# A change to a kernel

A Trainium2 kernel in Tile for eight cores. Each change is traced through the code before it is run; then its result is given, and at the end why.

## The inputs

From the reference program:

~~~python
D_MODEL = 1024
BATCH = 1
SEQ = 1024
DEPTH = 2
N_MIXERS = 4
PLE_DIM = 256
D_FF = 4 * D_MODEL
NORM_EPS = 1e-6
A_HEADS = 8
A_DV = D_MODEL // A_HEADS
A_DQK = A_DV // 2
A_CHUNK = 128
A_SPLITS = (A_HEADS * A_DQK, A_HEADS * A_DQK, D_MODEL, D_MODEL, A_HEADS, A_HEADS)
B_HEADS = 8
B_DK = 128
B_DV = D_MODEL // B_HEADS
B_FDIM = B_HEADS * B_DK
B_CHUNK = 16
B_SPLITS = (B_FDIM, B_FDIM, D_MODEL, D_MODEL)
C_HALF = 2 * D_MODEL
C_GROUPS = 8
C_GROUP_W = C_HALF // C_GROUPS
C_CHUNK = 128
D_RNN = D_MODEL
D_BLOCK_W = 256
D_BLOCKS = D_RNN // D_BLOCK_W
D_CONV = 4
RG_C = 8.0
kernel_name = 'hybrid_mlstm_hgrn2_gmlp_rglru_trunk'
~~~

The reference program's inputs, by name, type and shape, before any split over the cores:

~~~text
x: bfloat16 [1, 1024, 1024]
p: bfloat16 [2, 1, 1024, 256]
norm_gains: bfloat16 [2, 5, 1024]
mlp_w_up: bfloat16 [2, 1024, 4096]
mlp_w_down: bfloat16 [2, 4096, 1024]
ple_w_up: bfloat16 [2, 256, 1024]
ple_w_gate: bfloat16 [2, 1024, 1024]
a_w_in: bfloat16 [1, 1024, 3088]
a_ig_bias: bfloat16 [1, 8]
a_fg_bias: bfloat16 [1, 8]
a_head_gain: bfloat16 [1, 8, 128]
a_w_out: bfloat16 [1, 1024, 1024]
b_w_in: bfloat16 [1, 1024, 4096]
b_lower_bound: bfloat16 [2, 1024]
b_head_gain: bfloat16 [1, 8, 128]
b_w_out: bfloat16 [1, 1024, 1024]
c_w_in: bfloat16 [0, 1024, 4096]
c_ln_gain: bfloat16 [0, 2048]
c_ln_bias: bfloat16 [0, 2048]
c_spatial_w: bfloat16 [0, 8, 128, 128]
c_spatial_b: bfloat16 [0, 8, 128]
c_w_out: bfloat16 [0, 2048, 1024]
d_w_in: bfloat16 [0, 1024, 2048]
d_conv_w: bfloat16 [0, 4, 1024]
d_conv_b: bfloat16 [0, 1024]
d_w_a: bfloat16 [0, 4, 256, 256]
d_b_a: bfloat16 [0, 1024]
d_w_x: bfloat16 [0, 4, 256, 256]
d_b_x: bfloat16 [0, 1024]
d_lambda: bfloat16 [0, 1024]
d_w_out: bfloat16 [0, 1024, 1024]
~~~

## The kernel

This version passes the check below. Parts that the changes do not touch are left out, as marked.

~~~python
import numpy as np
import ml_dtypes
import concourse.bass as bass
import concourse.tile as tile
from concourse import mybir
from concourse.kernels.custom_comms.mesh import tile_mesh_allgather_device
from concourse.libnrt import PhysicalAddress, get_dma_mask_from_physical, logical_to_physical_core_id
AF = mybir.ActivationFunctionType
OP = mybir.AluOpType
AX = mybir.AxisListType
BF = mybir.dt.bfloat16
F32 = mybir.dt.float32
ALL = ("core_a", "core_b", "hbm")
EPS = 1e-6
RG = [list(range(8))]
def input_shard_spec():
    return {
        "x": (None, ALL, None),
        "p": (None, None, ALL, None),
        "mlp_w_up": (None, None, "hbm"),
        "mlp_w_down": (None, "hbm", None),
    }
# ... lines 23 to 48 left out
def _rank_table():
    t = np.zeros((8, 128, 24), np.float32)
    for c in range(8):
        t[c, :, c] = 1.0
        for j in range(8):
            t[c, :, 8 + j] = 0.0 if j < c else -1e30
            t[c, :, 16 + j] = 1.0 if j < c else 0.0
    return t
def kernel(tc, ins, outs):
    nc = tc.nc
    out = outs[0]
    V, S, G, PE = nc.vector, nc.scalar, nc.gpsimd, nc.tensor
# ... lines 61 to 78 left out
    with ctx:
        cp = ctx.enter_context(tc.sbuf_pool(name="cp", bufs=1))
        ap_ = ctx.enter_context(tc.sbuf_pool(name="ap", bufs=1))
        wp = ctx.enter_context(tc.sbuf_pool(name="wp", bufs=7))
        pp = ctx.enter_context(tc.psum_pool(name="pp", bufs=7))
        pd = ctx.enter_context(tc.psum_pool(name="pd", bufs=1))
        def bank(dtype=F32, name="bk"):
            n = 512 if dtype == F32 else 1024
            return pp.tile([128, n], dtype, name=name, tag="bk")
        def act(shape, dtype, tag, bufs=1):
            return ap_.tile(shape, dtype, name=tag, tag=tag, bufs=bufs)
        def mm(out_, lhsT, rhs, start, stop, skip=False):
            return PE.matmul(out_, lhsT, rhs, start=start, stop=stop, skip_group_check=skip)
        from concourse.mybir import DependencyInfo, DependencyClass, DependencyReason
        c_a = cp.tile([128, 384], BF, name="c_a")
        S.dma_start(out=c_a[:], in_=cadram[:, :])
        blb = cp.tile([2, 1024], BF, name="blb")
        S.dma_start(out=blb[:], in_=ins["b_lower_bound"][:, :])
# ... lines 97 to 99 left out
        gr = cp.tile([80, 128], BF, name="gr")
        hr = cp.tile([16, 128], BF, name="hr")
        nc.sync.dma_start(out=gr[:], in_=ins["norm_gains"][:, :, :].rearrange("l n (k c) -> (l n k) c", c=128))
        ident, maskneg = c_a[:, 0:128], c_a[:, 128:256]
        c_b = cp.tile([128, cB.shape[1]], BF, name="c_b")
        lm, lu = c_b[:, 0:1024], c_b[:, 1024:1152]
        low = c_b[:, 1152:1408].rearrange("p (l t) -> p l t", l=4)
        c8 = cp.tile([8, f8.shape[1]], F32, name="c8")
        id8, ones8 = c8[:, 0:8], c8[:, 8:136]
        cb8 = cp.tile([8, b8c.shape[1]], BF, name="cb8")
        delta_t = cb8[:, 0:1024].rearrange("p (h t) -> p h t", h=8)
        selhp_t = cb8[:, 1024:1536].rearrange("p (h t) -> p h t", h=4)
        S.dma_start(out=hr[0:8, :], in_=ins["a_head_gain"][0])
        S.dma_start(out=hr[8:16, :], in_=ins["b_head_gain"][0])
        gb = cp.tile([8, 2], BF, name="gb")
        S.dma_start(out=gb[:, 0:1], in_=ins["a_ig_bias"][0:1, :].rearrange("a h -> h a"))
        S.dma_start(out=gb[:, 1:2], in_=ins["a_fg_bias"][0:1, :].rearrange("a h -> h a"))
        G.dma_start(out=c8[:], in_=f8dram[:, :])
        G.dma_start(out=cb8[:], in_=b8dram[:, :])
        rk = cp.tile([128, 24], F32, name="rk")
        G.dma_start(out=rk[:], in_=rkdram[bass.ds(pid, 1), :, :].rearrange("a p c -> (a p) c"))
# ... lines 121 to 123 left out
        LIM = 4
        def wdma(out_, in_):
            d = nc.sync.dma_start(out=out_, in_=in_)
            if len(wq) >= LIM:
                tc.add_manual_dep(d.ins, wq[-LIM].name, DependencyInfo(DependencyClass.Sync, DependencyReason.DATA), reason="dma window")
            wq.append(d.ins)
        def slab_cols(w, c0, n=512):
            t = wp.tile([128, 4096], BF, name="w", tag="w")
            v = t[:, 0 : 8 * n].rearrange("p (k n) -> p k n", k=8)
            src = w.rearrange("(k p) n -> p k n", p=128)
            for k in range(0, 8, 2):
                wdma(v[:, k : k + 2], src[:, k : k + 2, c0 : c0 + n])
            return v
        def slab_rows(w, r0, nk=4):
            t = wp.tile([128, 4096], BF, name="w", tag="w")
            v = t[:, 0 : nk * 1024].rearrange("p (k n) -> p k n", k=nk)
            src = w[r0 : r0 + nk * 128, :].rearrange("(k p) n -> p k n", p=128)
            for k in range(nk):
                wdma(v[:, k : k + 1], src[:, k : k + 1])
            return v
        ones = cp.tile([128, 128], BF, name="ones")
        V.memset(ones[:], 1.0)
        epsc = cp.tile([128, 2], F32, name="epsc")
        V.memset(epsc[:, 0:1], EPS)
        V.memset(epsc[:, 1:2], EPS * EPS**0.5)
        wz = cp.tile([128, 512], BF, name="wz")
        V.memset(wz[:], 0.0)
        dmy = pd.tile([128, 512], F32, name="dmy", tag="dmy")
        def warm(n, src):
            for _ in range(n):
                PE.matmul(dmy[:, 0 : src.shape[-1]], ones[:], src, start=True, stop=True, skip_group_check=True)
        hT = act([128, 8, 128], F32, "hT")
# ... lines 156 to 158 left out
        gT = cp.tile([128, 96], F32, name="gT")
# ... lines 160 to 163 left out
        gprod = cp.tile([128, 48], F32, name="gprod")
        NEXT = {(0, 1): (0, 2), (0, 4): (1, 0), (1, 1): (1, 2)}
# ... lines 166 to 170 left out
        def gain(l, n):
            return gT[:, (l * 5 + n) * 8 : (l * 5 + n) * 8 + 8]
        def after(a, b):
            tc.add_manual_dep(a.ins, b.ins.name, DependencyInfo(DependencyClass.NoSync, DependencyReason.DATA), reason="order")
        def bc(ap2, n):
            return ap2.unsqueeze(2).to_broadcast([ap2.shape[0], ap2.shape[1], n])
        def bm(ap2, m):
            return ap2.unsqueeze(1).to_broadcast([ap2.shape[0], m, ap2.shape[1]])
        def sumsq(sq3, nk, out_):
            for k in range(nk):
                mm(out_, ones[:], sq3[:, k], k == 0, k == nk - 1)
        def rsq(out_, in_, scale, bias, tmp):
            if bias is None:
                S.activation(tmp, in_, AF.Ln, scale=scale)
            else:
                S.activation(tmp, in_, AF.Ln, bias=bias, scale=scale)
            S.activation(out_, tmp, AF.Exp, scale=-0.5)
        def hsq(want_rt, src=None):
            sq = act([128, 8, 128], BF, "sqh")
            for a in (0, 4):
                S.activation(sq[:, a : a + 4], (hT if src is None else src)[:, a : a + 4], AF.Square)
            ss = bank(name="ss")
            sumsq(sq, 8, ss[:, 0:128])
            if want_rt:
                for k in range(8):
                    mm(ss[:, 128:129], sq[:, k], ones[:, 0:1], k == 0, k == 7)
            return ss
        def rnorm(ss, want_rt=True):
            t1 = act([128, 129], F32, "rbt")
            r = act([128, 129], F32, "rb")
            S.activation(t1[:], ss[:, 0:129], AF.Ln, bias=epsc[:, 0:1], scale=1.0 / 1024)
            S.activation(r[:], t1[:], AF.Exp, scale=-0.5)
            return r[:, 0:128], r[:, 128:129]
        def proj_T(hg, slab, bk, j0=0, halves=(0, 1), ms=range(4)):
            for half in halves:
                for m in ms:
                    for k in range(4 * half, 4 * half + 4):
                        mm(bk[:, m * 128 : (m + 1) * 128], slab[:, k, (j0 + m) * 128 : (j0 + m + 1) * 128], hg[:, k],
                           k == 0 and m == 0, k == 7 and m == 3, skip=True)
        def proj_tok(hg, slab, bk, n=512):
            for k in range(8):
                mm(bk[:, 0:n], hg[:, k], slab[:, k, 0:n], k == 0, k == 7)
        def v4(b):
            return b[:].rearrange("p (m t) -> p m t", m=4)
        def hgold(l, n, behind=None):
            g = act([128, 8, 128], BF, "hgold")
            nxt = NEXT.get((l, n))
            for a in (0, 4):
                if nxt is None:
                    g_ = G.tensor_copy(g[:, a : a + 4], hT[:, a : a + 4])
                else:
                    g_ = G.tensor_tensor(g[:, a : a + 4], hT[:, a : a + 4], bc(gain(*nxt)[:, a : a + 4], 128), OP.mult)
                if behind is not None:
                    after(g_, behind)
            return g
        def finish(l, n, old, yg, ygg, ss, mk_yg=None, q2=None):
            t1 = act([128, 128], F32, "pnt")
            r = act([128, 128], BF, "pnr")
# ... lines 229 to 252 left out
            return hg
        def postnorm(bks, l, n, old, q2=None, fill=None):
            gg = gpo.get((l, n))
            sq = act([128, 8, 128], BF, "sqh")
# ... lines 257 to 259 left out
            def view(b, a0, a1):
                return b[:, 0 : (a1 - a0) * 128].rearrange("p (m t) -> p m t", m=a1 - a0)
# ... lines 262 to 269 left out
            def mk_yg(i):
                return [V.tensor_tensor(yg[:, a0:a1], view(b, a0, a1), bc(gain(l, n)[:, a0:a1], 128), OP.mult)
                        for b, a0, a1 in bks if a0 // 4 == i]
            return finish(l, n, old, yg, ygg, ss, mk_yg if gg is not None else None, q2)
        def sigmoid_steps(e, out_):
            V.tensor_scalar(e, e, 1e18, None, OP.min)
            S.activation(e, e, AF.Ln, bias=1.0)
            S.activation(out_, e, AF.Exp, scale=-1.0)
        def pair_swap(dst, src):
            with tc.collective(replica_groups=RG, shared_outs=[dst], sems=1, alternate_barrier_sems=True) as tcc:
                for arm in tc.SwitchCoreId([mybir.EngineType.Pool], n=256):
                    me = arm.logical
                    peer = logical_to_physical_core_id(me - me % 8 + (me % 8 ^ 1), arm.node_id_4, trn_type="TRN2")
                    pa = PhysicalAddress.from_phys(peer)
                    tcc.remote_dma(dst, src, remote_sem=tcc.sems[0], pid=pa.pnc, routing_id=pa.rid,
                                   dma_engine_mask=get_dma_mask_from_physical(arm.pa.phys, peer))
                tcc.wait_inc(tcc.sems[0], 16, acquire=[dst])
        mlp_mark = []
        def mlp(l, hg, late=None):
# ... lines 289 to 294 left out
            for o, j in ((0, 0), (0, 1), (1, 0), (1, 1), (0, 2), (1, 2), (0, 3), (1, 3)):
# ... lines 296 to 298 left out
                S.activation(rl[:], bk[:], AF.Relu)
                if o == 0 and j == 1:
                    old = act([128, 2, 8, 64], BF, "hgold")
                    for t in range(2):
                        G.tensor_copy(old[:, t], hT[:, :, 64 * t : 64 * t + 64])
                    ss = hsq(False)
                    q2 = act([128, 128], F32, "q2")
                    S.activation(q2[:], ss[:, 0:128], AF.Square, bias=epsc[:, 1:2], scale=EPS**0.5 / 1024)
                mlp_mark.append(V.tensor_tensor(fT[:, o, 4 * j : 4 * j + 4].rearrange("p a t -> p (a t)"), rl[:], rl[:], OP.mult).ins)
            sd = [slab_rows(wd, 512 * j) for j in range(4)]
            if late is not None:
                late()
            pb = act([128, 8, 128], BF, "yT")
            for i in range(2):
                bk = bank(name="dn")
                for k in range(16):
                    for m in range(4):
                        c = (4 * i + m) * 128
                        mm(bk[:, m * 128 : m * 128 + 128], sd[k // 4][:, k % 4, c : c + 128], fT[:, 1, k],
                           k == 0 and m == 0, k == 15 and m == 3, skip=True)
                (S.copy if i == 0 else V.tensor_copy)(pb[:, 4 * i : 4 * i + 4], v4(bk))
            pin = act([128, 8, 128], BF, "b3")
            pair_swap(pin[:], pb[:])
            return old, q2, pin, sd, fT
        def ple_pre(l, done):
            pps = bank(BF, "pps")
            for k in range(2):
                PE.transpose(pps[:, k * 128 : (k + 1) * 128], pt[l][:, k * 128 : (k + 1) * 128], ident)
            pT = act([128, 2, 128], BF, "pT")
            S.copy(pT[:].rearrange("p a t -> p (a t)"), pps[:, 0:256])
            sl = slab_rows(ins["ple_w_up"][l], 0, 2)
            pu = act([128, 2, 8, 64], BF, "pu")
            pug = act([128, 2, 8, 64], BF, "pug")
            pugg = act([128, 2, 8, 64], BF, "pugg") if (l, 4) in gpo else pug
            bks = []
            for i in range(2):
# ... lines 335 to 338 left out
                        mm(bk[:, m * 128 : (m + 1) * 128], sl[:, k, (4 * i + m) * 128 : (4 * i + m + 1) * 128], pT[:, k], k == 0, k == 1)
            def evac():
                for i, bk in enumerate(bks):
                    sl_ = slice(4 * i, 4 * i + 4)
                    src = bk[:].rearrange("p (m t c) -> p m t c", m=4, t=2)
                    def dst(x):
                        return x[:].rearrange("p t m c -> p m t c")[:, sl_]
                    def gb4(g_):
                        return g_[:, sl_].unsqueeze(2).unsqueeze(3).to_broadcast([128, 4, 2, 64])
                    S.copy(dst(pu), src)
                    V.tensor_tensor(dst(pug), src, gb4(gain(l, 4)), OP.mult)
                    if (l, 4) in gpo:
                        V.tensor_tensor(dst(pugg), src, gb4(gpo[(l, 4)]), OP.mult)
                return pu, pug, pugg
            done.append(evac)
        def ple(l, st, pus):
            old3, q2, pin, sd, fT = st
            pu, pug, pugg = pus
            th = [slice(0, 64), slice(64, 128)]
            def sp(tag):
                return act([128, 2, 8, 64], BF, tag)
            sq3, yg3, hb = sp("sqh"), sp("yg"), sp("hg")
            ss3 = bank(name="ss3")
            n0, n1, nr_ = act([128, 128], F32, "pn0"), act([128, 128], F32, "pnt"), act([128, 128], BF, "pnr")
            if l == 0:
                old, sqo = sp("b1"), sp("b6")
            def c4(bk, n=8):
                return bk[:, 0 : n * 64].rearrange("p (m t) -> p m t", m=n)
            def dn_mm(bk, t, a0, a1, ks):
                for k in ks:
                    for m in range(a0, a1):
                        mm(bk[:, (m - a0) * 64 : (m - a0) * 64 + 64], sd[k // 4][:, k % 4, m * 128 : (m + 1) * 128], fT[:, 0, k, th[t]],
                           k == 0 and m == a0, False, skip=True)
            def dn_end(bk, t, a0, a1):
                mm(c4(bk, a1 - a0), ident, pin[:, a0:a1, th[t]], False, True, skip=True)
                src = c4(bk, a1 - a0)
                S.activation(sq3[:, t, a0:a1], src, AF.Square)
                V.tensor_tensor(yg3[:, t, a0:a1], src, bc(gain(l, 3)[:, a0:a1], 64), OP.mult)
            def n_sum(t):
                for k in range(8):
                    mm(ss3[:, th[t]], ones[:], sq3[:, t, k], k == 0, k == 7)
            def n_r(t):
                V.scalar_tensor_tensor(n0[:, th[t]], ss3[:, th[t]], 1.0 / 1024, q2[:, th[t]], OP.mult, OP.add)
                rsq(nr_[:, th[t]], n0[:, th[t]], 1.0, None, n1[:, th[t]])
            def n_hb(t, between=None):
                V.tensor_tensor(yg3[:, t], yg3[:, t], bm(nr_[:, th[t]], 8), OP.mult)
                if between is not None:
                    between()
                V.tensor_tensor(hb[:, t], old3[:, t], yg3[:, t], OP.add)
            def n_hT(t):
                if l == 0:
                    h_ = hT[:, :, th[t]]
                    V.tensor_tensor(h_, h_, yg3[:, t], OP.add)
                    G.tensor_tensor(old[:, t], h_, bc(gain(*NEXT[(0, 4)]), 64), OP.mult)
                    G.tensor_tensor(sqo[:, t], h_, h_, OP.mult)
            dA = bank(name="dn")
            dn_mm(dA, 0, 0, 8, range(16))
            dn_end(dA, 0, 0, 8)
            dB = bank(name="dn")
            dn_mm(dB, 1, 0, 6, range(5))
            n_sum(0)
            n_r(0)
            n_hb(0)
            n_hT(0)
            dn_mm(dB, 1, 0, 6, range(5, 16))
            dn_end(dB, 1, 0, 6)
            dB = bank(name="dn")
            dn_mm(dB, 1, 6, 8, range(16))
            dn_end(dB, 1, 6, 8)
            sl = [slab_cols(ins["ple_w_gate"][l], 512 * i) for i in range(2)]
            sg, sq, yg, z = sp("og"), sp("sqh"), sp("yg"), sp("yT")
            gts = {}
            fl = "p a t -> p (a t)"
            A0, A1, B0, B1 = (0, 0), (0, 1), (1, 0), (1, 1)
            def gate(p, ks=range(8)):
                t, i = p
                if p not in gts:
                    gts[p] = bank(name="gt")
                for k in ks:
                    for m in range(4):
                        mm(gts[p][:, m * 64 : m * 64 + 64], sl[i][:, k, m * 128 : m * 128 + 128], hb[:, t, k],
                           k == 0 and m == 0, k == 7 and m == 3, skip=True)
            def pc(x, p):
                return x[:, p[0], 4 * p[1] : 4 * p[1] + 4]
            def sig(p, step):
                s_ = pc(sg, p)
                if step == 0:
                    S.activation(s_.rearrange(fl), gts[p][:, 0:256], AF.Exp, scale=-1.0)
                elif step == 1:
                    V.tensor_scalar(s_, s_, 1e18, None, OP.min)
                else:
                    S.activation(s_, s_, AF.Ln if step == 2 else AF.Exp, bias=1.0 if step == 2 else 0.0, scale=1.0 if step == 2 else -1.0)
            def prod(p):
                V.tensor_tensor(pc(z, p), pc(sg, p), pc(pu, p), OP.mult)
                V.tensor_tensor(pc(sq, p), pc(z, p), pc(z, p), OP.mult)
            gate(A0, range(3))
            n_sum(1)
            n_r(1)
            gate(A0, range(3, 8))
            sig(A0, 0)
            n_hb(1, lambda: sig(A0, 1))
            gate(A1)
            sig(A1, 0)
            sig(A0, 2)
            sig(A1, 1)
            n_hT(1)
            sig(A0, 3)
            sig(A1, 2)
            prod(A0)
            sig(A1, 3)
            gate(B0)
            gate(B1, range(6))
            ss = bank(name="ssy")
            lr = act([128, 129], F32, "rbt")
            rbf = act([128, 128], BF, "pn2")
            def ysum(t):
                for k in range(8):
                    mm(ss[:, th[t]], ones[:], sq[:, t, k], k == 0 and t == 0, k == 7, skip=True)
            def y_r(t, end=0, between=None):
                S.activation(lr[:, 64 * t : 64 * t + 64 + end], ss[:, 64 * t : 64 * t + 64 + end], AF.Ln, bias=epsc[:, 0:1], scale=1.0 / 1024)
                if between is not None:
                    between()
                S.activation(rbf[:, th[t]], lr[:, th[t]], AF.Exp, scale=-0.5)
            def scaled_y(dst, src, t):
                V.tensor_tensor(dst[:, t], sg[:, t], src[:, t], OP.mult)
            def times_r(x, t, ks=slice(0, 8)):
                V.tensor_tensor(x[:, t, ks], x[:, t, ks], bm(rbf[:, th[t]], ks.stop - ks.start), OP.mult)
            if l == 1:
                fb = [[bank(name="fb") for _ in range(2)] for _ in range(2)]
                ft = [[act([128, 512], BF, f"b{2 * t + i + (3 if t else 0)}") for i in range(2)] for t in range(2)]
                def tok(t, x, first, i):
                    for k in range(4 * i, 4 * i + 4):
                        c = (k % 4) * 128
                        mm(fb[t][i][th[t], c : c + 128], x[:, t, k], ident, first and k == 4 * i, not first and k == 4 * i + 3, skip=True)
                def tok_y(t):
                    for i in range(2):
                        times_r(yg, t, slice(4 * i, 4 * i + 4))
                        tok(t, yg, False, i)
                def store(t, i):
                    (S.copy if i == 0 else V.tensor_copy)(ft[t][i][th[t]], fb[t][i][th[t]])
                sig(B0, 0)
                prod(A1)
                sig(B0, 1)
                ysum(0)
                gate(B1, range(6, 8))
                for i in range(2):
                    tok(0, hb, True, i)
                scaled_y(yg, pug, 0)
                sig(B0, 2)
                y_r(0, between=lambda: sig(B1, 0))
                tok_y(0)
                for i in range(2):
                    tok(1, hb, True, i)
                sig(B0, 3)
                sig(B1, 1)
                sig(B1, 2)
                prod(B0)
                sig(B1, 3)
                store(0, 0)
                store(0, 1)
                prod(B1)
                ysum(1)
                scaled_y(yg, pug, 1)
                y_r(1)
                tok_y(1)
                store(1, 0)
                store(1, 1)
                return ft
            ygg = sp("ygg")
            hy, yy = sp("b7"), sp("b4")
            hg = act([128, 8, 128], BF, "hg")
            abc = bank(name="abc")
            r32 = act([128, 129], F32, "r32")
            def hyp(t):
                G.tensor_tensor(hy[:, t], hT[:, :, th[t]], yg[:, t], OP.mult)
            def squares(t):
                S.activation(yy[:, t], yg[:, t], AF.Square)
            def add_sums(t, *is_):
                for i in is_:
                    x = (sqo, hy, yy)[i]
                    for k in range(8):
                        mm(abc[:, 129 * i + 64 * t : 129 * i + 64 * t + 64], ones[:], x[:, t, k], k == 0 and i == 0 and t == 0, False, skip=True)
                    for k in range(8):
                        mm(abc[th[t], 129 * i + 128 : 129 * i + 129], x[:, t, k], ones[:, 0:1], False, k == 7 and i == 2 and t == 1, skip=True)
            gate(B1, range(6, 8))
            warm(2, wz[:])
            sig(B0, 0)
            prod(A1)
            sig(B0, 1)
            sig(B0, 2)
            sig(B1, 0)
            scaled_y(yg, pug, 0)
            hyp(0)
            sig(B0, 3)
            sig(B1, 1)
            sig(B1, 2)
            ysum(0)
            add_sums(0, 0)
            warm(3, wz[:])
            scaled_y(ygg, pugg, 0)
            prod(B0)
            sig(B1, 3)
            add_sums(1, 0)
            y_r(0)
            prod(B1)
            squares(0)
            ysum(1)
            for t in range(2):
                for k in range(8):
                    mm(ss[th[t], 128:129], sq[:, t, k], ones[:, 0:1], False, k == 7, skip=True)
            scaled_y(yg, pug, 1)
            hyp(1)
            y_r(1)
            scaled_y(ygg, pugg, 1)
            times_r(ygg, 0)
            times_r(ygg, 1)
            for t in range(2):
                V.tensor_tensor(hg[:, :, th[t]], old[:, t], ygg[:, t], OP.add)
            S.activation(lr[:, 128:129], ss[:, 128:129], AF.Ln, bias=epsc[:, 0:1], scale=1.0 / 1024)
            S.activation(r32[:], lr[:], AF.Exp, scale=-0.5)
            squares(1)
            warm(2, sg[:, 1].rearrange(fl))
            add_sums(0, 1, 2)
            u = act([128, 129], F32, "h2")
            def late_sums():
                add_sums(1, 1, 2)
                A, B, C = (abc[:, 129 * i : 129 * i + 129] for i in range(3))
                V.tensor_tensor(u[:], C, r32[:], OP.mult)
                V.scalar_tensor_tensor(u[:], B, 2.0, u[:], OP.mult, OP.add)
                V.tensor_tensor(u[:], u[:], r32[:], OP.mult)
                V.tensor_tensor(u[:], u[:], A, OP.add)
            def update(step):
                for t in range(2):
                    if step == 0:
                        times_r(yg, t)
                    else:
                        V.tensor_tensor(hT[:, :, th[t]], hT[:, :, th[t]], yg[:, t], OP.add)
            return hg, update, u, late_sums
        W = ins["a_w_in"][0]
        ins_wo0 = ins["a_w_out"][0]
        order = tc.manual_schedule(engines={mybir.EngineType.PE, mybir.EngineType.Pool, mybir.EngineType.DVE, mybir.EngineType.Activation})
        order.__enter__()
        hg = act([128, 8, 128], BF, "hg")
        sq = act([128, 8, 128], BF, "sqh")
        for i in range(2):
            V.tensor_tensor(hg[:, 4 * i : 4 * i + 4], xv[i], bc(gain(0, 0)[:, 4 * i : 4 * i + 4], 128), OP.mult)
            S.activation(sq[:, 4 - 4 * i : 8 - 4 * i], xv[1 - i], AF.Square)
        lbo = act([128, 2, 1024], F32, "Alo")
        lb, oml = lbo[:, 0], lbo[:, 1]
        lbk = [bank(name="lbk") for _ in range(2)]
        for i in range(2):
            mm(lbk[i][:], c_a[0:2, 256:384], blb[:, 512 * i : 512 * i + 512], True, True)
        ss = bank(name="ss")
        warm(1, wz[:])
        for i, k in enumerate((4, 5, 6, 7, 0, 1, 2, 3)):
            mm(ss[:, 0:128], ones[:], sq[:, k], i == 0, i == 7)
        for k in range(8):
            mm(ss[:, 128:129], sq[:, k], ones[:, 0:1], k == 0, k == 7)
        gbk = bank(name="gbk")
        wg = wp.tile([128, 8, 16], BF, name="wg", tag="wg", bufs=1)
        nc.sync.dma_start(out=wg[:], in_=W.rearrange("(k p) n -> p k n", p=128)[:, :, 3072:3088], allow_slow_non_contiguous=True)
        for g in range(2):
            for k in range(8):
                mm(gbk[0:8, g * 128 : (g + 1) * 128], wg[:, k, 8 * g : 8 * g + 8], hg[:, k], k == 0, k == 7)
        rb, rt = rnorm(ss)
        for a in (0, 4):
            S.copy(hT[:, a : a + 4], xv[a // 4])
        PE.transpose(gps[:, 96:112], hr[:], ident[0:16, 0:16])
        V.tensor_copy(gT[:, 80:96], gps[:, 96:112])
        slk = slab_cols(W, 512)
        kbk = bank(name="kbk")
        proj_tok(hg, slk, kbk)
        def r8(tag, n=128):
            return act([8, n], F32, "r8" + tag)
        gb32 = cp.tile([8, 2], F32, name="gb32")
        V.tensor_copy(gb32[:], gb[:])
        zg = act([8, 2, 128], F32, "zg")
        V.tensor_tensor(zg[:], gbk[0:8, 0:256].rearrange("p (a t) -> p a t", a=2), bm(rb[0:8, :], 2), OP.mult)
        li, fzb, nab, e8, lf = r8("li"), r8("fz"), r8("na"), r8("e"), r8("lf")
        V.tensor_scalar(fzb[:], zg[:, 1], gb32[:, 1:2], None, OP.add)
        V.scalar_tensor_tensor(nab[:], fzb[:], -1.0, fzb[:], OP.mult, OP.min)
        S.activation(e8[:], nab[:], AF.Exp)
        S.activation(e8[:], e8[:], AF.Ln, bias=1.0)
        V.tensor_scalar(li[:], zg[:, 0], gb32[:, 0:1], None, OP.add)
        V.scalar_tensor_tensor(lf[:], fzb[:], 0.0, e8[:], OP.min, OP.subtract)
        b8, a8, A8 = r8("b"), r8("a"), r8("A")
        V.tensor_tensor_scan(b8[:], ones8, lf[:], 0.0, OP.mult, OP.add)
        V.tensor_tensor(a8[:], li[:], b8[:], OP.subtract)
        V.tensor_tensor_scan(A8[:], a8[:], a8[:], -3e38, OP.max, OP.max)
        sp = act([8, 2], F32, "sp")
        V.tensor_copy(sp[:, 0:1], b8[:, 127:128])
        V.tensor_copy(sp[:, 1:2], A8[:, 127:128])
        spall = act([8, 8, 2], F32, "spall")
        tile_mesh_allgather_device(tc, spall[:], sp[:], "R p f -> S p R f", replica_groups=RG, stream="small")
        wk8, nA = r8("wk"), act([8, 1], F32, "nA")
        V.tensor_scalar(nA[:], A8[:, 127:128], -1.0, None, OP.mult)
        kb = act([128, 512], BF, "b7")
        S.activation(kb[:], kbk[:], AF.Copy, scale=rt)
        S.activation(wk8[:], a8[:], AF.Exp, bias=nA[:])
        for i in range(2):
            S.activation(lb[:, 512 * i : 512 * i + 512], lbk[i][:], AF.Exp)
        va = act([128, 8, 132], BF, "va")
        G.memset(va[:, :, 128:129], 1.0)
        slv = [slab_cols(W, 1024 + 512 * i) for i in range(2)]
        vbs = [bank(name="vb0"), bank(name="vb1")]
        tps = bank(name="tps")
        proj_tok(hg, slv[0], vbs[0])
        PE.transpose(tps[:, 0:8], wk8[:], id8)
        PE.transpose(tps[:, 8:16], a8[:], id8)
        kTb = bank(BF, "kTb")
        for hp in range(4):
            PE.transpose(kTb[:, hp * 128 : hp * 128 + 128], kb[:, hp * 128 : hp * 128 + 128], ident)
        proj_tok(hg, slv[1], vbs[1])
        for i in range(2):
            S.activation(va[:, 4 * i : 4 * i + 4, 0:128], v4(vbs[i]), AF.Copy, scale=rt)
        wkr = act([128, 8], F32, "wkr")
        V.tensor_scalar(wkr[:], tps[:, 0:8], rt, None, OP.mult)
        aT = act([128, 8], F32, "aT")
        V.tensor_copy(aT[:], tps[:, 8:16])
        kw = act([128, 8, 64], BF, "b0")
        V.tensor_tensor(kw[:], kbk[:].rearrange("p (h d) -> p h d", h=8), bc(wkr[:], 64), OP.mult)
        kT = act([128, 4, 128], BF, "b3")
# ... lines 661 to 708 left out
        def rows(bk, g, x8, stop):
            for hh in range(4):
                mm(bk[:, hh * 128 : hh * 128 + 128], delta_t[:, 2 * hh + g], x8, hh == 0, stop and hh == 3, skip=True)
# ... lines 712 to 734 left out
        for e, j in ((G, 4), (V, 0), (G, 5), (V, 1), (G, 6)):
            e.tensor_tensor(qwj[:, j], qw[:], bc(wpc[:, :, j], 128), OP.mult)
            if e is V and j < 2:
                V.tensor_tensor(PT[j][:].rearrange("p a t -> p (a t)"), sbs[j][:], exs[j][:], OP.mult)
        og = act([128, 8, 128], BF, "og")
# ... lines 740 to 743 left out
        def gate_scale(i):
            V.tensor_tensor(ts_[i][:], v4(gbs[i]), bm(rb, 4), OP.mult)
        def gate_tail(i, step):
            sg_ = og[:, 4 * i : 4 * i + 4]
            if step == 0:
                S.activation(sg_, ts_[i][:], AF.Exp, scale=-1.0)
            elif step == 1:
                V.tensor_scalar(sg_, sg_, 1e18, None, OP.min)
            else:
                S.activation(sg_, sg_, AF.Ln, bias=1.0)
                S.activation(sg_, sg_, AF.Exp, scale=-1.0)
        u4 = uall[:].rearrange("p j (a t) -> p j a t", a=4)
        nj = act([128, 4, 8], F32, "nj")
        nst = act([128, 4], F32, "nst")
        nb = act([128, 4, 128], BF, "b7")
        Ds = [act([128, 512], F32, "D", bufs=2) for _ in range(2)]
        yT = act([128, 8, 128], BF, "yT")
        sqn = [act([128, 512], BF, "sqn", bufs=2) for _ in range(2)]
        nr = act([128, 8, 128], BF, "yg")
        t1 = [act([128, 512], F32, "lnt", bufs=2) for _ in range(2)]
        rh = [act([128, 4, 128], BF, "rh", bufs=2) for _ in range(2)]
        nbs, dbs, ebs, mbs = [None] * 2, [None] * 2, [None] * 2, [None] * 2
        def own(g):
            nbs[g] = bank(name="nb_")
            for hh in range(4):
                mm(nbs[g][:, hh * 128 : hh * 128 + 128], va[:, 2 * hh + g, 0:128], PT[g][:, hh], hh == 0, False, skip=True)
        def den(g, step):
            if step == 0:
                ebs[g] = bank(name="eb")
                rows(ebs[g], g, em2[:], True)
            elif step == 1:
                dbs[g] = bank(name="db")
                mm(dbs[g][:], ones[:], PT[g][:].rearrange("p a t -> p (a t)"), True, False, skip=True)
            elif step == 2:
                for hh in range(4):
                    mm(dbs[g][:, hh * 128 : hh * 128 + 128], nb[hv[g], hh], qw[hv[g], hh], False, hh == 3, skip=True)
            elif step == 3:
                S.activation(Ds[g][:], dbs[g][:], AF.Square)
            else:
                V.tensor_tensor(Ds[g][:], Ds[g][:], ebs[g][:], OP.max)
        def inter(g):
            for j in (0, 4, 1, 5, 6, 2, 3):
                for hh in range(4):
                    mm(nbs[g][:, hh * 128 : hh * 128 + 128], u4[hv[g], j, hh, 0:128], qwj[hv[g], j, hh], False,
                       hh == 3 and j == 3, skip=True)
            S.activation(sqn[g][:], nbs[g][:], AF.Square)
        def gained(g):
            V.tensor_tensor(nr[:, g::2], v4(nbs[g]), bc(gT[:, 80 + g : 88 : 2], 128), OP.mult)
        def normed(g, q):
            n_ = nr[:, 4 * q + g : 4 * q + 4 : 2]
            V.tensor_tensor(n_, n_, rh[g][:, 2 * q : 2 * q + 2], OP.mult)
        def head_sum(g):
            mbs[g] = bank(name="mb")
            mm(mbs[g][:], ones[:], sqn[g][:], True, True)
        def head_norm(g):
            V.scalar_tensor_tensor(Ds[g][:], Ds[g][:], 128 * EPS, mbs[g][:], OP.mult, OP.add)
        def norm_r(g, q, step):
            c = slice(256 * q, 256 * q + 256)
            if step == 0:
                S.activation(t1[g][:, c], Ds[g][:, c], AF.Ln, scale=1.0 / 128)
            else:
                S.activation(rh[g][:].rearrange("p a t -> p (a t)")[:, c], t1[g][:, c], AF.Exp, scale=-0.5)
        def gate_out(g):
            V.tensor_tensor(yT[:, 4 * g : 4 * g + 4], nr[:, 4 * g : 4 * g + 4], og[:, 4 * g : 4 * g + 4], OP.mult)
        bks = []
        WO = ((0, 4), (4, 6), (6, 8))
        def w_out_half(i, hf, ms=None):
            a0, a1 = WO[i]
            ms = range(a0, a1) if ms is None else ms
            if hf == 0 and ms[0] == a0:
                bks.append((bank(name=f"wo{i}"), a0, a1))
            for m in ms:
                for k in range(4 * hf, 4 * hf + 4):
                    c = (m - a0) * 128
                    mm(bks[i][0][:, c : c + 128], swo[m // 4][:, k, (m % 4) * 128 : (m % 4 + 1) * 128], yT[:, k],
                       m == a0 and k == 0, m == a1 - 1 and k == 7, skip=True)
        gbs[0] = bank(name="ob")
        den(0, 0)
        den(1, 0)
        proj_T(hg, slo[0], gbs[0], halves=(0,))
        own(0)
        own(1)
        den(0, 1)
        den(1, 1)
        proj_T(hg, slo[0], gbs[0], halves=(1,))
        V.tensor_tensor(nj[:], u4[:, :, :, 128].rearrange("p j a -> p a j"), wpc[:], OP.mult)
        V.tensor_reduce(nst[:], nj[:], AX.X, OP.add)
        V.tensor_copy(nb[:], bc(nst[:], 128))
        for j in (2, 3):
            V.tensor_tensor(qwj[:, j], qw[:], bc(wpc[:, :, j], 128), OP.mult)
        den(0, 2)
        den(1, 2)
        gate_scale(0)
        den(0, 3)
        gate_tail(0, 0)
        den(1, 3)
        den(0, 4)
        gate_tail(0, 1)
        den(1, 4)
        inter(0)
        inter(1)
        gate_tail(0, 2)
        gbs[1] = bank(name="ob")
        head_sum(0)
        proj_T(hg, slo[1], gbs[1], halves=(0,), ms=(0, 1))
# ... lines 849 to 852 left out
        proj_T(hg, slo[1], gbs[1], halves=(0,), ms=(2, 3))
        gained(1)
        proj_T(hg, slo[1], gbs[1], halves=(1,))
# ... lines 856 to 869 left out
        gate_tail(1, 2)
        warm(3, sqn[1][:])
        warm(2, nr[:, 0:4].rearrange("p a t -> p (a t)"))
        w_out_half(0, 0)
        gate_out(1)
# ... lines 875 to 878 left out
        order.__exit__(None, None, None)
        old = hgold(0, 1)
        ld = [nc.sync.dma_start(out=pt[l][:], in_=ins["p"][l, 0]) for l in range(2)]
        for d in ld:
            tc.add_manual_dep(d.ins, wq[-1].name, DependencyInfo(DependencyClass.NoSync, DependencyReason.DATA), reason="late load")
        def late_loads():
            ld = [nc.sync.dma_start(out=c_b[:], in_=cbdram[:, :])]
            for d in ld:
                tc.add_manual_dep(d.ins, wq[-1].name, DependencyInfo(DependencyClass.NoSync, DependencyReason.DATA), reason="late load")
        fin = []
        hg = postnorm(bks, 0, 1, old, fill=lambda: ple_pre(0, fin))
        pu0 = fin[0]()
        st = mlp(0, hg, late_loads)
        lbi = V.tensor_scalar(lb, lb, 1e18, None, OP.min)
        tc.add_manual_dep(lbi.ins, mlp_mark[-1].name, DependencyInfo(DependencyClass.NoSync, DependencyReason.DATA), reason="late")
        S.activation(lb, lb, AF.Ln, bias=1.0)
        S.activation(lb, lb, AF.Exp, scale=-1.0)
        S.activation(oml, lb, AF.Identity, scale=-1.0, bias=1.0)
        order = tc.manual_schedule(engines={mybir.EngineType.PE, mybir.EngineType.Pool, mybir.EngineType.DVE, mybir.EngineType.Activation})
        order.__enter__()
        hg, update, h2, late_sums = ple(0, st, pu0)
        W = ins["b_w_in"][0]
        cs2 = [slice(0, 512), slice(512, 1024)]
        slz = [slab_cols(W, 1024 + 512 * i) for i in range(2)]
        zbs = [bank(name="zb0"), None]
        for k in range(8):
            mm(zbs[0][:], hg[:, k], slz[0][:, k], k == 0, k == 7)
            if k == 1:
                late_sums()
        rb, rt = rnorm(h2)
        zbs[1] = bank(name="zb1")
        proj_tok(hg, slz[1], zbs[1])
        nrt = act([128, 1], F32, "nrt")
        S.activation(nrt[:], rt, AF.Copy, scale=-1.0)
        lf = act([128, 1024], BF, "b0")
        key = act([128, 1024], BF, "b1")
        kw = act([128, 1024], BF, "b2")
        va = act([128, 1024], BF, "va")
        es = [act([128, 512], F32, "D", bufs=2) for _ in cs2]
        l1s = [act([128, 512], F32, "lnt", bufs=2) for _ in cs2]
        l2s = [act([128, 512], F32, "ogt", bufs=2) for _ in cs2]
        sgs = [act([128, 512], BF, "rl", bufs=2) for _ in cs2]
        exs = [act([128, 512], BF, "sqn", bufs=2) for _ in cs2]
        eos = [act([128, 512], F32, "eo", bufs=2) for _ in cs2]
        slv = [slab_cols(W, 2048 + 512 * i) for i in range(2)]
        vbs = [bank(name="vb1"), bank(name="vb0")][::-1]
        slq = [slab_cols(W, 512 * g) for g in range(2)]
        def sig_head(i):
            S.activation(es[i][:], zbs[i][:], AF.Exp, scale=nrt[:])
            V.tensor_scalar(es[i][:], es[i][:], 1e18, None, OP.min)
            V.tensor_tensor(l2s[i][:], es[i][:], lb[:, cs2[i]], OP.mult)
            G.tensor_tensor(eos[i][:], es[i][:], oml[:, cs2[i]], OP.mult)
        def sig_l1(i):
            S.activation(l1s[i][:], es[i][:], AF.Ln, bias=1.0)
        def sig_l2(i):
            S.activation(l2s[i][:], l2s[i][:], AF.Ln, bias=1.0)
            V.tensor_tensor(lf[:, cs2[i]], l2s[i][:], l1s[i][:], OP.subtract)
        sig_head(0)
# ... lines 937 to 941 left out
        for i in range(2):
            S.activation(sgs[i][:], l1s[i][:], AF.Exp, scale=-1.0)
        proj_tok(hg, slv[0], vbs[0])
        for k in range(4):
            mm(vbs[1][:], hg[:, k], slv[1][:, k], k == 0, False)
        xus = []
        for i, cs in enumerate(cs2):
            V.tensor_tensor(key[:, cs], eos[i][:], sgs[i][:], OP.mult)
            xus.append(bank(name="xu"))
            mm(xus[i][:], lu, lf[:, cs], True, True)
            S.activation(exs[i][:], xus[i][:], AF.Exp)
        S.activation(va[:, cs2[0]], vbs[0][:], AF.Copy, scale=rt)
        gs = bank(name="gs")
        for h in range(8):
            mm(gs[:, h : h + 1], lf[:, h * 128 : h * 128 + 128], ones[:, 0:1], True, True)
        g1 = act([128, 8], F32, "g1")
        for k in range(4, 8):
            mm(vbs[1][:], hg[:, k], slv[1][:, k], False, k == 7)
        V.tensor_copy(g1[:], gs[:, 0:8])
        for i, cs in enumerate(cs2):
            V.tensor_tensor(kw[:, cs], key[:, cs], exs[i][:], OP.mult)
        V.tensor_scalar(va[:, cs2[1]], vbs[1][:], rt, None, OP.mult)
        update(0)
        gall = act([128, 8, 8], F32, "gall")
        tile_mesh_allgather_device(tc, gall[:], g1[:], "R p f -> S p R f", replica_groups=RG, stream="small")
        qT = act([128, 8, 128], BF, "b4")
        kT = act([128, 8, 128], BF, "b3")
        Es = []
        def decays(g, units):
            if len(Es) == g:
                Es.append(act([128, 4, 8, 128], BF, f"E{g}" if g else "E"))
            for u in units:
                hh, q = u // 2, u % 2
                h = 4 * g + hh
                eb = bank(name="eb")
                mm(eb[:], lf[:, h * 128 : h * 128 + 128], lm[:, 512 * q : 512 * q + 512], True, True)
                S.activation(Es[g][:, hh, 4 * q : 4 * q + 4].rearrange("p a t -> p (a t)"), eb[:], AF.Exp)
        decays(0, (0, 1))
        qbs = [bank(name="qb0"), None]
        proj_T(hg, slq[0], qbs[0], halves=(0,))
# ... lines 982 to 989 left out
        tile_mesh_allgather_device(tc, uall[:], up[:], "R p f -> S p R f", replica_groups=RG)
        Ahi = act([128, 8, 128], BF, "b7")
        G.memset(Ahi[:], 0.0)
        gm, dl = act([128, 8, 8], F32, "gm"), act([128, 8, 8], F32, "dl")
# ... lines 994 to 1005 left out
        proj_T(hg, slq[0], qbs[0], halves=(1,))
# ... lines 1007 to 1012 left out
        X = act([128, 7, 8, 128], BF, "X")
# ... lines 1014 to 1016 left out
        def vw(ap3, side, n):
            return ap3.rearrange("p h (b two n) -> p h b two n", two=2, n=n)[:, :, :, side]
        def half(ap2, n):
            return ap2.rearrange("p (b two n) -> p b two n", two=2, n=n)[:, :, 1]
        def scaled(g):
            hs = slice(4 * g, 4 * g + 4)
            for l in (6, 5, 4, 3, 2, 1, 0):
                n = 1 << l
                for side, src in ((0, kT), (1, qT)):
                    e = V if side == 0 or l < 4 else G
                    e.tensor_tensor(vw(X[:, l, hs], side, n), vw(Es[g][:, :, l], side, n), vw(src[:, hs], side, n), OP.mult)
            V.tensor_tensor(qg[:, hs], Es[g][:, :, 7], qT[:, hs], OP.mult)
# ... lines 1029 to 1056 left out
        def masked(todo):
            for a, b, c in todo:
                V.tensor_tensor(a, b, c, OP.mult)
# ... lines 1060 to 1063 left out
        def gate_head(i):
            gbs.append(bank(name="ob"))
            proj_T(hg, slo[i], gbs[i])
        def gate_scale(i):
            V.tensor_tensor(ts_[i][:], v4(gbs[i]), bm(rb, 4), OP.mult)
        def gate_tail(i, step):
            sg_ = og[:, 4 * i : 4 * i + 4]
            if step == 0:
                S.activation(sg_, ts_[i][:], AF.Exp, scale=-1.0)
            elif step == 1:
                V.tensor_scalar(sg_, sg_, 1e18, None, OP.min)
            elif step == 2:
                S.activation(sg_, sg_, AF.Ln, bias=1.0)
            else:
                S.activation(sg_, sg_, AF.Exp, scale=-1.0)
                og_last.append(G.tensor_tensor(sg_, sg_, ts_[i][:], OP.mult))
        obs = []
        og_last = []
        def intra(g):
            ob = bank(name="oh")
            obs.append(ob)
            for hh in range(4):
                h = 4 * g + hh
                o_ = ob[:, hh * 128 : hh * 128 + 128]
                vh = va[:, h * 128 : h * 128 + 128]
                mm(o_, vh, Ahi[:, h], hh == 0, False, skip=True)
                mm(o_, vh, Adg[:, h], False, False, skip=True)
                for l in range(4):
                    n = 1 << l
                    mm(half(o_, n), vh, Alo[:, l, h].rearrange("p (b n) -> p b n", n=n), False, False, skip=True)
        def weigh(e, g, *js):
            for j in js:
                uj = uall[:, j].rearrange("p (h t) -> p h t", h=8)
                if e is S:
                    for h in range(4 * g, 4 * g + 4):
                        S.activation(uj[:, h], uj[:, h], AF.Copy, scale=dj[:, j, h : h + 1])
                else:
                    e.tensor_tensor(uj[:, 4 * g : 4 * g + 4], uj[:, 4 * g : 4 * g + 4], bc(dj[:, j, 4 * g : 4 * g + 4], 128), OP.mult)
# ... lines 1102 to 1107 left out
        def inter(g):
            for j in (0, 4, 5, 1, 2, 6, 3):
                for hh in range(4):
                    h = 4 * g + hh
                    mm(obs[g][:, hh * 128 : hh * 128 + 128], uall[:, j, h * 128 : h * 128 + 128], qg[:, h], False, hh == 3 and j == 3, skip=True)
            S.activation(sqn[g][:], obs[g][:], AF.Square)
        def gated(g):
            for hh in range(4):
                h = 4 * g + hh
                V.scalar_tensor_tensor(ng[g][:, hh], v4(obs[g])[:, hh], gT[:, 88 + h : 89 + h], og[:, h], OP.mult, OP.mult)
        def head_norm(g):
            mbs[g] = bank(name="mb")
            mm(mbs[g][:], ones[:], sqn[g][:], True, True)
            rsq(rh[g][:].rearrange("p a t -> p (a t)"), mbs[g][:], 1.0 / 128, epsc[:, 0:1], lt[g][:])
            V.tensor_tensor(yT[:, 4 * g : 4 * g + 4], ng[g][:], rh[g][:], OP.mult)
        swo = [slab_cols(ins["b_w_out"][0], 512 * i) for i in range(2)]
        bks = []
        def w_out_half(i, hf, ms=None):
            a0, a1 = WO[i]
            ms = range(a0, a1) if ms is None else ms
            if hf == 0 and ms[0] == a0:
                bks.append((bank(name=f"wo{i}"), a0, a1))
            for m in ms:
                for k in range(4 * hf, 4 * hf + 4):
                    c = (m - a0) * 128
                    mm(bks[i][0][:, c : c + 128], swo[m // 4][:, k, (m % 4) * 128 : (m % 4 + 1) * 128], yT[:, k],
                       m == a0 and k == 0, m == a1 - 1 and k == 7, skip=True)
# ... lines 1135 to 1176 left out
        old = hgold(1, 1, behind=og_last[-1])
        fin = []
        hg = postnorm(bks, 1, 1, old, fill=lambda: ple_pre(1, fin))
# ... lines 1180 to 1185 left out
        rv = [[act([128, 2, 4, 512], BF, "E"), act([128, 2, 4, 512], BF, "E1")], [act([128, 4, 512], BF, "X"), act([128, 4, 512], BF, "agA")],
              [wp.tile([128, 4, 512], BF, name="w", tag="w") for _ in range(2)]]
# ... lines 1188 to 1221 left out
~~~

## The check

Each version is built for the chip and then run in the instruction-level simulator with its race detector on. The run must end, and the outputs must be finite and agree with the reference within bounds. A version can fail by a data race, a semaphore race, a deadlock, NaN or inf, wrong values, a read of memory that it has not written, or a refusal by the build. The simulator fills memory that was never written with NaN and refuses most reads of bytes that still belong to an earlier tile. Tile gives a tile its slot at its first write; tiles of one tag take their slots in the order in which the code first writes them, while other ready work may be reordered; a deadlock over slots is found when the kernel is built. The race detector takes semaphore waits and drains, with what follows from them, as order. Queue order serves between TensorE's matmuls and transposes, except in the row-tile case below; on another engine it does not order a compute instruction's write after an earlier compute instruction's read, whatever the distance. It also counts as data races, when nothing orders them, two engines on one PSUM bank and 32-partition quadrant, reads included; two matmuls from different row tiles of one tiling mode into one bank and quadrant; and two Pool instructions in which different Q7 cores both read or both write the same 16 partitions, the cores being counted from each operand's start partition. A wait on an engine's compute instruction covers its earlier compute instructions. Most reads of SBUF or PSUM bytes last written under another tensor's name are refused, padding included.

## Change 1, to the kernel above

~~~diff
--- before.py
+++ after.py
@@ -357,11 +357,11 @@
             th = [slice(0, 64), slice(64, 128)]
             def sp(tag):
                 return act([128, 2, 8, 64], BF, tag)
-            sq3, yg3, hb = sp("sqh"), sp("yg"), sp("hg")
+            sq3, yg3, hb = sp("sqh"), sp("yg"), sp("hg" if l else "b0")
             ss3 = bank(name="ss3")
             n0, n1, nr_ = act([128, 128], F32, "pn0"), act([128, 128], F32, "pnt"), act([128, 128], BF, "pnr")
             if l == 0:
-                old, sqo = sp("b1"), sp("b6")
+                old = sp("b1")
             def c4(bk, n=8):
                 return bk[:, 0 : n * 64].rearrange("p (m t) -> p m t", m=n)
             def dn_mm(bk, t, a0, a1, ks):
@@ -390,7 +390,6 @@
                     h_ = hT[:, :, th[t]]
                     V.tensor_tensor(h_, h_, yg3[:, t], OP.add)
                     G.tensor_tensor(old[:, t], h_, bc(gain(*NEXT[(0, 4)]), 64), OP.mult)
-                    G.tensor_tensor(sqo[:, t], h_, h_, OP.mult)
             dA = bank(name="dn")
             dn_mm(dA, 0, 0, 8, range(16))
             dn_end(dA, 0, 0, 8)
@@ -428,8 +427,10 @@
                     V.tensor_scalar(s_, s_, 1e18, None, OP.min)
                 else:
                     S.activation(s_, s_, AF.Ln if step == 2 else AF.Exp, bias=1.0 if step == 2 else 0.0, scale=1.0 if step == 2 else -1.0)
-            def prod(p):
+            def prod(p, between=None):
                 V.tensor_tensor(pc(z, p), pc(sg, p), pc(pu, p), OP.mult)
+                if between is not None:
+                    between()
                 V.tensor_tensor(pc(sq, p), pc(z, p), pc(z, p), OP.mult)
             gate(A0, range(3))
             n_sum(1)
@@ -504,74 +505,48 @@
                 store(1, 0)
                 store(1, 1)
                 return ft
-            ygg = sp("ygg")
-            hy, yy = sp("b7"), sp("b4")
+            ygg, hn, sqn_ = sp("ygg"), sp("b6"), sp("b7")
             hg = act([128, 8, 128], BF, "hg")
-            abc = bank(name="abc")
-            r32 = act([128, 129], F32, "r32")
-            def hyp(t):
-                G.tensor_tensor(hy[:, t], hT[:, :, th[t]], yg[:, t], OP.mult)
-            def squares(t):
-                S.activation(yy[:, t], yg[:, t], AF.Square)
-            def add_sums(t, *is_):
-                for i in is_:
-                    x = (sqo, hy, yy)[i]
-                    for k in range(8):
-                        mm(abc[:, 129 * i + 64 * t : 129 * i + 64 * t + 64], ones[:], x[:, t, k], k == 0 and i == 0 and t == 0, False, skip=True)
-                    for k in range(8):
-                        mm(abc[th[t], 129 * i + 128 : 129 * i + 129], x[:, t, k], ones[:, 0:1], False, k == 7 and i == 2 and t == 1, skip=True)
+            def norm_y(t, e):
+                e.tensor_tensor(yg[:, t], yg[:, t], bm(rbf[:, th[t]], 8), OP.mult)
+                e.tensor_tensor(hn[:, t], hb[:, t], yg[:, t], OP.add)
             gate(B1, range(6, 8))
             warm(2, wz[:])
             sig(B0, 0)
-            prod(A1)
-            sig(B0, 1)
+            prod(A1, lambda: sig(B0, 1))
             sig(B0, 2)
             sig(B1, 0)
+            sig(B0, 3)
             scaled_y(yg, pug, 0)
-            hyp(0)
-            sig(B0, 3)
             sig(B1, 1)
             sig(B1, 2)
             ysum(0)
-            add_sums(0, 0)
             warm(3, wz[:])
-            scaled_y(ygg, pugg, 0)
-            prod(B0)
+            prod(B0, lambda: scaled_y(ygg, pugg, 0))
             sig(B1, 3)
-            add_sums(1, 0)
             y_r(0)
             prod(B1)
-            squares(0)
+            norm_y(0, G)
             ysum(1)
-            for t in range(2):
-                for k in range(8):
-                    mm(ss[th[t], 128:129], sq[:, t, k], ones[:, 0:1], False, k == 7, skip=True)
+            scaled_y(ygg, pugg, 1)
+            y_r(1)
             scaled_y(yg, pug, 1)
-            hyp(1)
-            y_r(1)
-            scaled_y(ygg, pugg, 1)
             times_r(ygg, 0)
             times_r(ygg, 1)
             for t in range(2):
                 V.tensor_tensor(hg[:, :, th[t]], old[:, t], ygg[:, t], OP.add)
-            S.activation(lr[:, 128:129], ss[:, 128:129], AF.Ln, bias=epsc[:, 0:1], scale=1.0 / 1024)
-            S.activation(r32[:], lr[:], AF.Exp, scale=-0.5)
-            squares(1)
+            norm_y(1, V)
+            for t in range(2):
+                S.activation(sqn_[:, t], hn[:, t], AF.Square)
+            warm(2, wz[:])
             warm(2, sg[:, 1].rearrange(fl))
-            add_sums(0, 1, 2)
-            u = act([128, 129], F32, "h2")
-            def late_sums():
-                add_sums(1, 1, 2)
-                A, B, C = (abc[:, 129 * i : 129 * i + 129] for i in range(3))
-                V.tensor_tensor(u[:], C, r32[:], OP.mult)
-                V.scalar_tensor_tensor(u[:], B, 2.0, u[:], OP.mult, OP.add)
-                V.tensor_tensor(u[:], u[:], r32[:], OP.mult)
-                V.tensor_tensor(u[:], u[:], A, OP.add)
+            u = bank(name="ss")
+            def late_sums(t):
+                for k in range(8):
+                    mm(u[:, th[t]], ones[:], sqn_[:, t, k], k == 0, k == 7)
             def update(step):
                 for t in range(2):
-                    if step == 0:
-                        times_r(yg, t)
-                    else:
+                    if step == t:
                         V.tensor_tensor(hT[:, :, th[t]], hT[:, :, th[t]], yg[:, t], OP.add)
             return hg, update, u, late_sums
         W = ins["a_w_in"][0]
@@ -818,11 +793,11 @@
                     mm(bks[i][0][:, c : c + 128], swo[m // 4][:, k, (m % 4) * 128 : (m % 4 + 1) * 128], yT[:, k],
                        m == a0 and k == 0, m == a1 - 1 and k == 7, skip=True)
         gbs[0] = bank(name="ob")
-        den(0, 0)
-        den(1, 0)
         proj_T(hg, slo[0], gbs[0], halves=(0,))
         own(0)
         own(1)
+        den(0, 0)
+        den(1, 0)
         den(0, 1)
         den(1, 1)
         proj_T(hg, slo[0], gbs[0], halves=(1,))
@@ -903,13 +878,20 @@
         zbs = [bank(name="zb0"), None]
         for k in range(8):
             mm(zbs[0][:], hg[:, k], slz[0][:, k], k == 0, k == 7)
-            if k == 1:
-                late_sums()
-        rb, rt = rnorm(h2)
+            if k in (2, 5):
+                late_sums(k // 5)
+        rbt, rb_ = act([128, 129], F32, "rbt"), act([128, 129], F32, "rb")
+        S.activation(rbt[:, 0:128], h2[:, 0:128], AF.Ln, bias=epsc[:, 0:1], scale=1.0 / 1024)
+        S.activation(rb_[:, 0:128], rbt[:, 0:128], AF.Exp, scale=-0.5)
+        rb, rt = rb_[:, 0:128], rb_[:, 128:129]
         zbs[1] = bank(name="zb1")
-        proj_tok(hg, slz[1], zbs[1])
+        for k in range(8):
+            mm(zbs[1][:], hg[:, k], slz[1][:, k], k == 0, k == 7)
+            if k == 2:
+                PE.transpose(h2[:, 128:129], rb_[0:1, 0:128], id8[0:1, 0:1])
         nrt = act([128, 1], F32, "nrt")
-        S.activation(nrt[:], rt, AF.Copy, scale=-1.0)
+        V.tensor_scalar(nrt[:], h2[:, 128:129], -1.0, None, OP.mult)
+        V.tensor_copy(rt, h2[:, 128:129])
         lf = act([128, 1024], BF, "b0")
         key = act([128, 1024], BF, "b1")
         kw = act([128, 1024], BF, "b2")
~~~

### Trace

1. Hunks in order.
 - `hb` goes from tag "hg" to "b0" for l=0. `sqo` (tag "b6") disappears, with its Pool square in `n_hT`.
 - `prod` gains a `between` callback.
 - The l=0 tail of `ple` is rewritten. `hy`, `yy`, `abc`, `r32` and the SBUF `u` go. `hn` ("b6"), `sqn_` ("b7") and a PSUM `u` (tag "bk") come. `late_sums` takes `t`; `update` adds one half per call.
 - In the first mixer, `den(0, 0)` and `den(1, 0)` move behind `own(0)` and `own(1)`, which changes bank order in "bk".
 - The caller runs `late_sums` at k=2 and k=5, builds `rb_` by hand, gets `rt` through a PE transpose into `h2[:, 128:129]`, and computes `nrt` on Vector from PSUM.

2. `hb` in "b0". The shape [128,2,8,64] bf16 is 2048 bytes, equal to the later `lf = act([128, 1024], BF, "b0")`. The printed earlier occupant is layer 0's `kw`, a mixer operand. Can `lf` collide? Its first write, in `sig_l2`, follows the last reads of `hb`: `gate(B1, range(6, 8))` and the two `hn` additions. All are emitted earlier and none needs `lf`. Part of `mlp` is left out, so tags there cannot be read; every tag visible in `ple`'s arguments differs from "b0". No cycle follows from printed lines.

3. "hg" without `hb`. The new `hg` is first written by `V.tensor_tensor(hg[:, :, th[t]], old[:, t], ygg[:, t], OP.add)`. Its predecessor is now the MLP input, read by matmuls that precede `dn_mm`. The wait is met earlier than before.

4. The sigmoid order. `prod(A1, lambda: sig(B0, 1))` runs z(A1), then the clamp of B0, then the square; `sig(B0, 0)` stands before and `sig(B0, 2)` after. `scaled_y(yg, pug, 0)` reads `sg[:, 0]`, that is A0 and A1, whose step 3 was issued before `gate(B0)`. `prod(B0, ...)` follows `sig(B0, 3)`; the callback reads only `sg[:, 0]`. For t=1, `scaled_y(ygg, pugg, 1)` comes after `sig(B1, 3)`. Every `sg` byte read has its final value.

5. Bank `ss`. `ysum(0)` has start only at k=0, t=0, clearing the bank's bits. `ysum(1)` never starts; its columns 64..127 have clear bits, so k=0 overwrites and k=1..7 add. Column 128 was formerly read through `lr[:, 128:129]`; that read is gone, and `y_r` is called with end=0 as before, so only 0..127 are read. ACT's `y_r(0)` read of this bank against PE's `ysum(1)` is a bank pair between engines, which Tile serializes. No unwritten column is touched.

6. `norm_y(0, G)`. Both operands lie in SBUF, which Pool needs since, as the Trainium skill states, GpSimd cannot reach PSUM. The second instruction reads `yg[:, 0]` written by the first. Do different Q7 cores meet? The skill says core k serves partitions 16k..16k+15 of every instruction; all operands start at partition 0, so each core meets only its own rows, and Tile supplies the wait for the RAW. `rbf[:, 0:64]` comes from `y_r(0)` before it. `yg[:, 0]` has no other writer afterwards.

7. `norm_y(1, V)` follows `y_r(1)` and `scaled_y(yg, pug, 1)`. Then `S.activation(sqn_[:, t], hn[:, t], AF.Square)` fills both halves. Value: `hb` is `old3 + yg3`, the bf16 residual; adding normalized `yg` gives the new residual, so its squares replace A + 2Br + Cr². Rounding differs at bf16 level only.

8. `update`. Formerly step 0 scaled both halves and step 1 added. Now yg is already scaled: step 0 adds th[0], step 1 adds th[1]. `update(0)` is printed; the call with 1 is not. The old addition happened only in the non-zero step, so a passing residual requires a second call; that it passes 1 is an inference from the name, since the old code would take any non-zero step. Could hT be read half updated? Between the calls the old code left hT stale, so a useful reader there would already have been wrong.

9. `late_sums`. k=2: 2//5=0; k=5: 5//5=1. Each runs eight matmuls into `u[:, 64t:64t+64]`, start at 0, stop at 7. The second start clears bits over the bank, not data, and group 0 is closed, so its sums stay. Does interleaving with the open `zbs[0]` group upset the group check, skip being off? They are different banks, and `vbs[1]` is likewise left open while `xus` and `gs` groups run with skip off. Accepted by the same form.

10. Bank rotation here: ss3, dA, dB, dB, four gates, ss, zb0, u, zb1. Seven after zb1 lies gate A1 or older in ring terms; all those have their reads emitted before the zb0 loop. `u` lives until `V.tensor_copy(rt, h2[:, 128:129])`, which needs only zb1's first three k steps. No slot waits on its own successor.

11. Transpose `PE.transpose(h2[:, 128:129], rb_[0:1, 0:128], id8[0:1, 0:1])`. Input [1,128] F32, identity [1,1] F32, output [128,1] F32 in PSUM; the same form as `PE.transpose(tps[:, 0:8], wk8[:], id8)` with 8 rows. Every row of `h2[:, 0:128]` is the same sum because lhsT is all ones, so row 0 holds r(t), and the output places r(t) on partition t: the meaning of `rt`. Bits cleared in that bank do not erase data, and columns 0..127 were already consumed by Ln.

12. Cycle through PE? The transpose waits for Exp, which waits for Ln, which waits for `late_sums(1)` at k=5 of zb0. PE issued that earlier. ACT ahead of Ln holds only the squares and their precursors. `nrt` and `rt` then wait for the transpose; `sig_head(0)` waits for `nrt`. The chain has one direction.

13. Row tiles and bank conflict on `h2`. K=1 against K=128 matmuls in the same bank: one 1-row instruction only, and an ACT chain stands between, so completion of the earlier ones is enforced. Vector reads column 128 after the transpose, ACT reads were before it.

14. `rb_` column 128 is written by Vector under `rb_`, before any read of `rt` as scale for `va`. `rbt` column 128 is unwritten and unread. `nrt` moves to Vector with one PSUM input, which is legal.

15. `den` move. First writes now run ob, nb0, nb1, eb0, eb1, db0, db1: still seven. Next are mb0 and ob1. If slots go round, ob1 inherits nb0, released by the square in `inter(0)` and by `gained(0)`, whose call is not printed (left-out lines stand just before `gained(1)`). `gained(0)` uses nbs[0] and gT and nothing of ob1; with free slots, db and eb are released already by `den(·, 3)` and `den(·, 4)`. `own` reads PT, written on Vector before this block. `den(g, 4)` still follows the `rows` matmuls. No wait points backward in the printed lines.

16. Weighing. No fault was found. The riskiest new access is the one-row transpose into column 128 of a bank also holding the sums; the dependence Ln, Exp, transpose, Vector read closes it. Residual doubt rests on the unseen second `update`, unseen "b0"/"b6"/"b7" users and bank order around `gained(0)`. The forecast is a pass.

Verdict before the run: it passes the check (chance of passing: 85 in 100).

### Result

The version passed the check.

## Why change 1 passed

A near version deadlocked:

~~~text
concourse.bass_interp.DeadlockException: Deadlock detected!
Tile hg_2331 (needed by I-2387, InstTensorTensor from kernel.py::537) is waiting for a slot of tag 'hg' (without tag= or offset=, a tile's tag is its name) of pool 'ap' (bufs=1); all of that tag's slots are held by hg_1873.
Tile w_2728 (needed by I-2729, InstDMACopy from kernel.py::126) is waiting for a slot of tag 'w' (without tag= or offset=, a tile's tag is its name) of pool 'wp' (bufs=7); all of that tag's slots are held by w_2398, w_2403, w_2466, w_2471, w_2478, w_2483, w_2723.
If the tiles on a line above must be live at the same time, raise bufs= for their tag or give some of them another tag.
[cut]
~~~

From that version to this one:

~~~diff
--- before.py
+++ after.py
@@ -358,5 +358,5 @@
             def sp(tag):
                 return act([128, 2, 8, 64], BF, tag)
-            sq3, yg3, hb = sp("sqh"), sp("yg"), sp("hg")
+            sq3, yg3, hb = sp("sqh"), sp("yg"), sp("hg" if l else "b0")
             ss3 = bank(name="ss3")
             n0, n1, nr_ = act([128, 128], F32, "pn0"), act([128, 128], F32, "pnt"), act([128, 128], BF, "pnr")
~~~

The easiest place to break was the slot of `hb`. The change makes `norm_y` read it late, in `e.tensor_tensor(hn[:, t], hb[:, t], yg[:, t], OP.add)`, and for t=1 that read stands behind `V.tensor_tensor(hg[:, :, th[t]], old[:, t], ygg[:, t], OP.add)`, the first write of the new `hg`. Vector's order is fixed by `manual_schedule`. With tag "hg" and bufs=1, that write needs the slot which `hb` holds until `norm_y(1, V)`, queued later on the same engine: a cycle.

The near version had that tag. Its message names it: `hg_2331`, needed by an InstTensorTensor, waits for the tag whose only slot is held by `hg_1873`, likely `hb`, since it is the tile of that tag written just before. The "w" line is likely the consequence: weight slabs for matmuls that read the new `hg` are never released.

`sp("hg" if l else "b0")` parts the two for l=0. The next "b0" tile there, `lf`, is first written in `sig_l2`, after every read of `hb`. For l=1 the function returns `ft` before a second "hg" tile, so the old tag is safe. Before the change `hb` was last read by `gate(B1, range(6, 8))`, ahead of that write.

On a chip. No chip run of this version is shown, and a pass in the simulator leaves that open.

The trace in hindsight. The forecast was right. Step 2 decided it: it names the `hn` additions as reads of `hb` and finds `lf` behind them. Step 3 saw the freed "hg" slot but only as "The wait is met earlier than before"; it did not notice that `norm_y(1, V)` reads `hb` after the write of the new `hg`, so that the old tag would have been a cycle.

Step 10 writes "Seven after zb1" where seven before is meant; there its own list, ss3, dA, dB, dB, four gates, ss, zb0, u, zb1, has gate A0, which is older than A1, so its conclusion holds. The order of that list is wrong at one place: `ss3` is first written in `n_sum(0)`, behind dA and the first dB, which leaves the tile seven before zb1 the same.

Step 8 (second `update`) and step 15 (`gained(0)`) rested on left-out lines; the pass settles both doubts, and those on unseen "b0", "b6" and "b7" users.

To carry over. When a change adds a late read of a tile whose tag has one buffer, check on the fixed engine order whether the next tile of that tag is first written before that read; if so, it is a cycle, which a higher bufs= for the tag removes, or another tag for the older tile whose next first write comes after that read.
